# A change to a kernel

A Trainium2 kernel in raw Bass. Each change is traced through the code before it is run; then its result is given, and at the end why.

## The inputs

From the reference program:

~~~python
D_MODEL = 1024
BATCH = 1
SEQ = 256
DEPTH = 2
MEM_LEN = 256
HEAD_DIM = 64
POOL_WINDOWS = (2, 4, 8, 16)
POOL_WIDTH = D_MODEL // 4
POOL_GROUP = POOL_WIDTH // len(POOL_WINDOWS)
DSA_HEADS = 8
DSA_WIDTH = DSA_HEADS * HEAD_DIM
DSA_PATTERNS = ((128, 1), (512, 4), (2048, 16))
DSA_BLOCK = 128
MEM_HEADS = 4
MEM_WIDTH = MEM_HEADS * HEAD_DIM
MIX_WIDTH = POOL_WIDTH + DSA_WIDTH + MEM_WIDTH
IN_WIDTH = POOL_WIDTH + 3 * DSA_WIDTH + MEM_WIDTH
SPLITS = (POOL_WIDTH, POOL_WIDTH + DSA_WIDTH, POOL_WIDTH + 2 * DSA_WIDTH, POOL_WIDTH + 3 * DSA_WIDTH)
ROPE_THETA = 500000.0
ROT_DIM = HEAD_DIM // 4
N_EXPERTS = 64
TOP_K = 8
N_GROUPS = 8
TOPK_GROUPS = 4
D_EXPERT = 256
D_SHARED = 256
ROUTED_SCALE = 2.5
MOE_BLOCK = 128
LN_EPS = 1e-5
DEEPNORM_ALPHA = (2 * DEPTH) ** 0.25
DEEPNORM_BETA = (8 * DEPTH) ** -0.25
kernel_name = "hybrid_pool_dilated_mem_moe_deepnorm"
F32 = jnp.float32
_drawn_inputs = setup_inputs
def setup_inputs(seed: int = 0) -> dict:
    key = jax.random.key(seed)
    ks = jax.random.split(key, 20)
    nrm = lambda k, shape, scale: jax.random.normal(k, shape, F32) * scale
    L, D, E = DEPTH, D_MODEL, N_EXPERTS
    return {
        "x": nrm(ks[0], (BATCH, SEQ, D), 1.0),
        "mem": nrm(ks[1], (BATCH, MEM_LEN, D), 1.0),
        "w_in": nrm(ks[2], (L, D, IN_WIDTH), D ** -0.5),
        "w_pool": nrm(ks[3], (L, len(POOL_WINDOWS), POOL_GROUP, POOL_GROUP), POOL_GROUP ** -0.5),
        "pool_scale": 1.0 + nrm(ks[4], (L, POOL_WIDTH), 0.1),
        "w_mem_kv": nrm(ks[5], (L, D, 2 * MEM_WIDTH), D ** -0.5),
        "w_out": nrm(ks[6], (L, MIX_WIDTH, D), MIX_WIDTH ** -0.5 * DEEPNORM_BETA),
        "ln1_g": 1.0 + nrm(ks[7], (L, D), 0.02),
        "ln1_b": nrm(ks[8], (L, D), 0.02),
        "w_router": nrm(ks[9], (L, D, E), D ** -0.5),
        "router_bias": nrm(ks[10], (L, E), 0.01),
        "w_gate": nrm(ks[11], (L, E, D, D_EXPERT), D ** -0.5),
        "w_up": nrm(ks[12], (L, E, D, D_EXPERT), D ** -0.5),
        "w_down": nrm(ks[13], (L, E, D_EXPERT, D), D_EXPERT ** -0.5 * DEEPNORM_BETA),
        "ws_gate": nrm(ks[14], (L, D, D_SHARED), D ** -0.5),
        "ws_up": nrm(ks[15], (L, D, D_SHARED), D ** -0.5),
        "ws_down": nrm(ks[16], (L, D_SHARED, D), D_SHARED ** -0.5 * DEEPNORM_BETA),
        "ln2_g": 1.0 + nrm(ks[17], (L, D), 0.02),
        "ln2_b": nrm(ks[18], (L, D), 0.02),
    }
def setup_inputs(seed=0):
    import zlib
    import numpy as np
    out = dict(_drawn_inputs(seed))
    spreads = {}
    factors = {}
    for name, (base, spread) in spreads.items():
        noise = np.random.default_rng([zlib.crc32(name.encode()), seed]).standard_normal(out[name].shape)
        drawn = base * np.exp(spread * noise) if base else spread * noise
        out[name] = __import__('jax').numpy.asarray(drawn.astype(out[name].dtype))
    for name, factor in factors.items():
        out[name] = (out[name] * factor).astype(out[name].dtype)
    return out
~~~

## The kernel

This version passes the check below. Parts that the changes do not touch are left out, as marked.

~~~python
from contextlib import ExitStack
import numpy as np
import concourse.bass as bass
from concourse import mybir
F32 = mybir.dt.float32
BF16 = mybir.dt.bfloat16
F32R = mybir.dt.float32r
I32 = mybir.dt.int32
ALU = mybir.AluOpType
ACT = mybir.ActivationFunctionType
AX = mybir.AxisListType
P = 128
DEPTH, D, S = 2, 1024, 256
NT = S // P
KD = D // P
# ... lines 16 to 22 left out
E, TOPK, GROUPS, TOP_GROUPS = 64, 8, 8, 4
F = 256
KF = F // P
SLOTS = 32
PAIRS = E // 2
SMALL_W = KD * E + E + 2 * HD + 2
# ... lines 29 to 32 left out
ROUNDS = P // SLOTS
ROUTED_SCALE = 2.5
ALPHA = float((2 * DEPTH) ** 0.25)
EPS = 1e-5
BIG = 1e30
# ... lines 38 to 45 stand in the diff
def constants():
    c = np.zeros((P, NCONST), np.float32)
    def put(name, v):
# ... lines 49 to 57 stand in the diff
    cos, sin = np.ones((P, S)), np.zeros((P, S))
    for h in range(0, P, HD):
        for d in range(ROT):
            cos[h + d] = np.cos(ang[:, d % half])
            sin[h + d] = np.sin(ang[:, d % half]) * (-1 if d < half else 1)
    put("cos", cos)
    put("sin", sin)
    qi, kj = np.arange(S)[:, None], np.arange(S)[None]
    m = np.zeros((S, S))
# ... lines 67 to 69 left out
    m = np.concatenate([m[:P, :P], m[P:]], axis=1)
    put("bias", np.where(m > 0, np.log(np.maximum(m, 1.0)) / SCALE, -BIG))
    s = np.arange(S)
    pool = np.zeros((S, len(WINDOWS), S), np.float32)
    for n, w in enumerate(WINDOWS):
        inside = (qi <= s[None]) & (qi > s[None] - w)
        pool[:, n] = inside / np.minimum(s + 1, w)[None] - (qi == s[None])
    pool = pool.reshape(NT, P, -1).transpose(1, 0, 2).reshape(P, -1)
    bits = np.concatenate([np.where(i < j, 0x3F80, 0), np.full((P, P), 0x3F80)], axis=1).astype(np.uint16)
    return c, bits.view(np.float32), np.ascontiguousarray(pool.astype(np.float32))
# ... lines 80 to 83 left out
def layer_fills(l):
# ... lines 85 to 89 left out
    f += [("raw0", 2), ("raw1", 3), ("raw2", 6), ("raw3", 7), ("v0", 0), ("v1", 1)]
    for c in range(HEAD_PAIRS):
        f += [(f"s{2 * c}", 4), (f"s{2 * c + 1}", 5)]
        f += {0: [("u", 2)], 1: [("qm", 3)], 2: [("pooled", 2)], 3: [("pmix", 3)],
# ... lines 94 to 100 stand in the diff
for _l in range(DEPTH):
    for _name, _b in layer_fills(_l):
        BANK_OF[_name] = _b
        ORDER[_l, _name] = _filled[_b]
        _filled[_b] += 1
CHUNKS = ["kv", "q", "k", "v", "uqm", "wo0", "wo1", "sgu"]
LAST_USE = ["vm", "raw1", "raw3", "v1", "qm", "wo2", "wo3", "sh1"]
# ... lines 108 to 111 left out
def build(nc, x, xt, first, memt, dense, shared_dn, small_w, ln1_g, ln1_b, w_gu, w_dn, ln2_g, ln2_b,
          consts, before_ones, pool_mat, out):
    with ExitStack() as ctx:
        def sb(name, shape, dt=F32):
            return ctx.enter_context(nc.sbuf_tensor(name, shape, dt))
        def sem(name):
            return ctx.enter_context(nc.semaphore(name))
        bank = [ctx.enter_context(nc.psum_tensor(f"bank{i}", [P, 512], F32)) for i in range(8)]
        acc = bank[0:4]
        G, H, Y = bank[4], bank[5], bank[6:8]
        slots = sb("slots", [P, 3, 3 * W_CHUNK])
        xs = sb("xs", [P, NT, D])
# ... lines 124 to 138 left out
        def part(n, dt=F32):
            v = low[:, off[0]:off[0] + n] if off[0] < YS_AT else high[:, off[0] - YS_AT:off[0] - YS_AT + n]
            off[0] += n
            assert off[0] <= YS_AT or off[0] - n >= YS_AT
            assert off[0] <= SCRATCH, off[0]
            return v if dt == F32 else v.bitcast(dt)
# ... lines 145 to 148 left out
        mixT = part(KD * S).rearrange("p (c s) -> p c s", s=S)
        vm = part(2 * S).rearrange("p (t n) -> p t n", t=2)
        uu = part(NT * 256).rearrange("p (t n) -> p t n", t=NT)
        pooledT = uu.rearrange("p t n -> p (t n)").rearrange("p (c s) -> p c s", s=S)
        raw = part(2 * 512).rearrange("p (b n) -> p b n", b=2)
        off[0] -= 2 * 512
        probs = [part(2 * 3 * P).rearrange("p (h n) -> p h n", h=2) for _ in range(2)]
        probs += [qkT[:, 4 * c:4 * c + 4, :].rearrange("p (h c) s -> p h (c s)", h=2) for c in range(2)]
        pT = part(2 * 512).rearrange("p (h n) -> p h n", h=2)
# ... lines 158 to 162 left out
        xsp = part(NT * 3 * D // 2, BF16).rearrange("p (t s d) -> p t s d", t=NT, s=3)
        xres = part(NT * D).rearrange("p (t d) -> p t d", t=NT)
        off[0] -= NT * D
        hT = part(2 * F)
        w3 = part(NT * E * 3 // 2, BF16).rearrange("p (t e s) -> p t e s", t=NT, s=3)
        off[0] += D - 2 * F - NT * E * 3 // 2
        xg_odd = part(KD * 2 * P)
        off[0] += 2 * D + 2 * P
        hh = part(2 * F).rearrange("p (t n) -> p t n", t=NT)
        sg = part(2 * F).rearrange("p (t n) -> p t n", t=NT)
        sel = part(2 * NT * P // 2, BF16).rearrange("p (b t c) -> p b t c", b=2, t=NT)
        pos = part(NT * E)
        off[0] = NT * 3 * D // 2 + D + KD * 2 * P
        sig = part(NT * E)
        biased = part(NT * E)
        masked = part(NT * E)
        chosen = part(NT * E)
        wts = part(NT * E)
        wres = part(NT * E)
# ... lines 182 to 190 stand in the diff
        assert off[0] <= YS_AT + 2 * D
        counts_i = sb("counts_i", [P, 1], I32)
        sdn = sb("sdn", [P, KF * D])
        xg = [v.rearrange("p (k r e s) -> p k r e s", k=KD, r=2, e=2)
# ... lines 195 to 199 left out
        wr = sw[:, 0:KD * E].rearrange("p (k e) -> p k e", k=KD)
        rb = sw[:, KD * E:KD * E + E]
        wp = sw[:, KD * E + E:KD * E + E + 2 * HD].rearrange("p (j d) -> p j d", j=2)
# ... lines 203 to 205 left out
        def cc(name):
            return cst[:, CONSTS[name][0]:CONSTS[name][1]]
        ident = cc("ident")
# ... lines 209 to 214 left out
        mv = small[:, 32:36].rearrange("p (t n) -> p t n", t=NT)
        rstd = small[:, 36:38]
        stats = small[:, 38:62].rearrange("p (t h n) -> p t h n", t=NT, h=2)
# ... lines 218 to 220 left out
        cntf = small[:, 68:69]
        unread = small[:, 69:70]
        varp = small[:, 70:72]
        full = [sem(f"bank{i}_full") for i in range(8)]
        read = [sem(f"bank{i}_read") for i in range(8)]
# ... lines 226 to 240 left out
        var_rd = sem("var_rd")
# ... lines 242 to 244 left out
        chosen_rd = sem("chosen_rd")
        route_rd = sem("route_rd")
        sd_in = sem("sd_in")
        w3_rd = sem("w3_rd")
        split_hi = sem("split_hi")
        split_rs = sem("split_rs")
        split_rd = sem("split_rd")
        ssilu = sem("ssilu")
# ... lines 253 to 256 left out
        class Pass:
            def __init__(self, tag):
                self.sel_rd = sem(f"{tag}_sel_rd")
                self.g_full = sem(f"{tag}_g_full")
# ... lines 261 to 278 left out
        def stand_alone(eng):
            eng.sem_inc(carried, 1)
# ... lines 281 to 286 left out
        def read_at(l, name):
            return read[BANK_OF[name]], ORDER[l, name] + 2
# ... lines 289 to 323 left out
        def _(sp):
# ... lines 325 to 337 left out
            def norms(l, g_, b_):
                sp.dma_start(lng, g_.rearrange("l (o d) -> l o d", o=1)[l].to_broadcast([P, D])).then_inc(ln_in, 16)
                sp.dma_start(lnb, b_.rearrange("l (o d) -> l o d", o=1)[l].to_broadcast([P, D])).then_inc(ln_in, 16)
# ... lines 341 to 357 left out
            for l in range(DEPTH):
# ... lines 359 to 362 left out
                for i in range(4 if l == 0 else 0):
                    a, z = i * 3 * 512, (i + 1) * 3 * 512
                    sp.dma_start(slots[:, 1, a:z], first[:, a:z]).then_inc(first_in[i], 16)
# ... lines 366 to 386 left out
                if l == 0:
                    sp.dma_start(xs[:], x[0].rearrange("(t p) d -> p t d", p=P)).then_inc(x_in, 16)
# ... lines 389 to 401 left out
                sp.wait_ge(*full_at(l, "wo2"))
                load_dn(main, l, 2, 2)
                sp.wait_ge(*full_at(l, "wo3"))
# ... lines 405 to 407 left out
                sp.wait_ge(*full_at(l, "sh1"))
                load_gu(main, l, 2, 2, (1,))
                run(main, l, l, None)
                with sp.If(count_in[sp.engine, l] > SLOTS):
# ... lines 412 to 415 left out
            for t, a, z in ((0, 0, D), (1, 0, D // 2), (1, D // 2, D)):
# ... lines 417 to 420 left out
                sp.dma_start(out[0, t * P:(t + 1) * P, a:z], xs[:, t, a:z]).then_inc(out_done, 16)
            sp.wait_ge(out_done, 16 * 3)
        @block.tensor
        def _(pe):
            def fill(l, name):
                pe.wait_ge(*free_at(l, name))
                return bank[BANK_OF[name]]
            def filled(l, name, ins):
                ins.then_inc(full[BANK_OF[name]], 1)
# ... lines 430 to 443 stand in the diff
                    stand_alone(pe)
                gb = G[:].bitcast(BF16)
                half = sel[:, q // 2 % 2, :, 64 * (q % 2):64 * (q % 2) + 64]
                for t in range(NT):
                    pe.transpose(gb[64 * t:64 * t + 64, 0:P], half[:, t, :], identb[:])
                for t in range(NT):
                    wq = w3[:, t].rearrange("p (r e) s -> p r (e s)", e=2)
                    m = pe.matmul(G[64 * t:64 * t + 64, 256:262], half[:, t, :], wq[:, q, :],
                                  start=True, stop=True)
                m.then_inc(ps.selT_ps, 1)
            def combine(ps, n, b, half):
                pe.wait_ge(ps.lo_rd, 2 * n + half + 1)
                for s in range(2):
                    for t in range(NT):
                        m = pe.matmul(acc[2 * t + half][:, :], selT[64 * t:64 * t + 64, b, :],
                                      ysp[64 * t:64 * t + 64, s, half * 512:(half + 1) * 512],
                                      start=False, stop=False, skip_group_check=True)
                if half:
                    m.then_inc(ps.comb, 1)
            def shared_turn(l, t):
                o = fill(l, f"shT{t}")
                pe.wait_ge(*read_at(l, f"sh{t}"))
                for kc in range(KF):
                    m = pe.transpose(o[:, kc * P:(kc + 1) * P], hh[:, t, kc::KF], ident)
# ... lines 468 to 474 stand in the diff
                o = fill(l, name)
                for kc in range(KF):
                    m = pe.matmul(o[:, :], shared_hT[:, (2 * t + kc) * P:(2 * t + kc + 1) * P],
                                  wd[:, kc, half * 512:(half + 1) * 512],
                                  start=kc == 0, stop=kc == KF - 1, skip_group_check=True)
                filled(l, name, m)
            def run(ps, l, turn, round_):
                base = turn * PAIRS
# ... lines 483 to 493 stand in the diff
                    filling = B + 1 < BLOCKS
                    fills = first_fill + 4 * B + 4 + 2 * j
                    if j == 0:
                        pe.wait_ge(ps.g_sb, first_fill + 4 * B + (4 if B else 2))
                    pe.wait_ge(ps.w_in[0][g], (turn * USES[g] + use) * 16 + 16)
                    if not first:
# ... lines 500 to 510 left out
                    if filling:
                        if j == 0:
                            pe.wait_ge(ps.sel_rd, first_block + B + 2)
                        for i in range(2):
                            if not first:
                                pe.wait_ge(ps.lo_rd, 2 * n - 1 + i)
# ... lines 517 to 522 stand in the diff
                    m.then_inc(ps.hT_ps, 1)
                    if not first:
                        if filling:
                            combine(ps, n - 1, 1 - b, 0)
# ... lines 527 to 529 left out
                    for half in range(2):
                        if filling:
                            pe.wait_ge(ps.g_sb, fills + half + 1)
                        elif not first:
                            pe.wait_ge(ps.lo_rd, 2 * n - 1 + half)
                        for kc in range(KF):
                            for t in range(NT):
                                for a in range(2):
                                    r0 = 64 * t + 32 * a
                                    m = pe.matmul(Y[half][r0:r0 + 32, :], hT[:, kc * P + 64 * a + 32 * t:kc * P + 64 * a + 32 * t + 32],
                                                  DN[g][:, a, kc, half * 512:(half + 1) * 512],
# ... lines 541 to 545 left out
                pairs_of_pass(base, body, 0, (lambda: load_count(pe, l)) if round_ is None else None)
                for half in range(2):
                    combine(ps, base + PAIRS - 1, 1, half)
            within = ExitStack()
            more_rounds(pe, run)
            for l in range(DEPTH):
# ... lines 552 to 587 left out
                else:
# ... lines 589 to 596 left out
                    for g in range(4):
                        pe.wait_ge(*read_at(l, f"xTa{g}"))
# ... lines 599 to 635 left out
                def pool_tokens():
                    pe.wait_ge(*read_at(l, "u"))
# ... lines 638 to 645 left out
                def pool_channels():
                    pe.wait_ge(*read_at(l, "pooled"))
# ... lines 648 to 655 left out
                def project(i, ks):
                    name, t, half = f"wo{i}", i // 2, i % 2
                    w = W[2 if half == 0 else 0]
                    if not any(j == i for j, _ in begun):
                        chunk_wait(l, 5 + half)
                        fill(l, name)
                    o = bank[BANK_OF[name]]
                    for k in ks:
                        pe.wait_ge(*read_at(l, "pmix" if k < 2 else f"o{k - 2}"))
                        first = not any(j == i for j, _ in begun)
                        begun.add((i, k))
                        m = pe.matmul(o[:, :], mixT[:, k, t * P:(t + 1) * P], w[:, k, :],
                                      start=first, stop=k == KD - 1, skip_group_check=True)
                    if k == KD - 1:
                        filled(l, name, m)
# ... lines 671 to 697 left out
                def outputs(c):
                    o = fill(l, f"o{c}")
                    for h in range(2):
                        pe.wait_ge(*read_at(l, f"pT{2 * c + h}"))
# ... lines 702 to 725 left out
                for name in ("v0", "v1"):
                    pe.wait_ge(*read_at(l, name))
# ... lines 728 to 738 left out
                for name in ("qm", "kmT", "vm") + (() if l else ("kmT1", "vm1")):
                    pe.wait_ge(*read_at(l, name))
# ... lines 741 to 743 left out
                project(0, [2, 3, 4, 5])
                project(1, [2, 3, 4, 5])
                turn_probs(4)
                scores(5)
                project(0, [0, 1])
                project(1, [0, 1])
                outputs(4)
                turn_probs(5)
                project(0, [6])
                project(1, [6])
                outputs(5)
                project(2, [0, 1])
# ... lines 756 to 762 stand in the diff
                        name = f"xTb{2 * t + j}"
                        o = fill(l, name)
                        for kk in range(4):
                            m = pe.transpose(o[:, kk * P:(kk + 1) * P], xs[:, t, 4 * j + kk::KD], ident)
                        filled(l, name, m)
                def router(t):
                    for j in range(2):
                        pe.wait_ge(*read_at(l, f"xTb{2 * t + j}"))
                    o = fill(l, f"logit{t}")
                    for k in range(KD):
                        m = pe.matmul(o[:, 0:E], xT[:, k, t * P:(t + 1) * P], wr[:, k, :],
                                      start=k == 0, stop=k == KD - 1)
                    filled(l, f"logit{t}", m)
                def shared_up(t, ks):
                    if ks[0] == 0:
                        fill(l, f"sh{t}")
                    o = bank[BANK_OF[f"sh{t}"]]
                    for k in ks:
                        m = pe.matmul(o[:, :], xT[:, k, t * P:(t + 1) * P], W[1][:, k, :],
                                      start=k == 0, stop=k == KD - 1)
# ... lines 783 to 798 stand in the diff
                for t in range(NT):
                    pe.matmul(o[:, t * E:(t + 1) * E], beforeb, ch[t], start=True, stop=True)
# ... lines 801 to 812 stand in the diff
        def _(act):
            def copy(out_, in_, **kw):
                return act.activation(out_, in_, ACT.Copy, **kw)
            def take(l, name):
                act.wait_ge(*full_at(l, name))
# ... lines 818 to 823 stand in the diff
                def g_quarter(B, quarter, src):
                    act.wait_ge(ps.g_full, first_fill + 4 * B + quarter + 1)
                    dst = xg[B % 2][:, 2 * quarter:2 * quarter + 2].rearrange("p k r e s -> p (k r e s)")
# ... lines 827 to 832 stand in the diff
                    if q // 2 + 1 < BLOCKS:
                        for f in range(2):
                            g_quarter(q // 2 + 1, 2 * (q % 2) + f, Y[f])
                    act.wait_ge(ps.selT_sb, n + 1)
                    for half in range(2):
                        act.wait_ge(ps.y_full, 2 * n + half + 1)
                        copy(ysp[:, 0, half * 512:(half + 1) * 512], Y[half][:, :], scale=wslot[:, b:b + 1])\
                            .then_inc(ps.hi_rd, 1)
                pairs_of_pass(base, body, 0, (lambda: load_count(act, l)) if round_ is None else None)
# ... lines 842 to 845 left out
            for l in range(DEPTH):
# ... lines 847 to 850 left out
                if l == 0:
                    for j in range(2):
                        name = f"kmT{j or ''}"
                        copy(kmT[:, j, :], take(l, name)[:, 0:S]).then_inc(read[BANK_OF[name]], 1)
                    for t in range(2):
                        name = f"vm{t or ''}"
                        copy(vm[:, t, :], take(l, name)[:, 0:256]).then_inc(read[BANK_OF[name]], 1)
# ... lines 858 to 860 left out
                if l:
                    for g in (0, 1, 2):
                        t, j = g // 2, g % 2
                        copy(xT[:, 4 * j:4 * j + 4, t * P:(t + 1) * P],
                             take(l, f"xTa{g}")[:, :].rearrange("p (k s) -> p k s", k=4)).then_inc(read[BANK_OF[f"xTa{g}"]], 1)
# ... lines 866 to 869 left out
                def exps(c):
                    i = c % 2
                    for h in range(2):
# ... lines 873 to 883 left out
                        m.then_inc(*((exp_rd, 1) if c < DSA_PAIRS else (read[BANK_OF[f"s{u}"]], 1)))
                def turned(c):
# ... lines 886 to 888 left out
                    for h in range(2):
                        name = f"pT{2 * c + h}"
                        s_ = take(l, name)
                        copy(pT[:, h, 0:w], s_[:, 0:w]).then_inc(read[BANK_OF[name]], 1)
                def heads_out(c):
                    name = f"o{c}"
                    copy(mixT[:, 2 + c, :], take(l, name)[:, 0:S]).then_inc(read[BANK_OF[name]], 1)
# ... lines 896 to 917 left out
                def split(t, part):
                    if part == 0:
                        act.wait_ge(*x_at(l, 0, t))
                        copy(xsp[:, t, 0, :], xs[:, t, :]).then_inc(split_hi, 1)
                    else:
                        act.wait_ge(split_rs, 2 * l + t + 1)
                        copy(xsp[:, t, 1, :], xres[:, t, :]).then_inc(split_hi, 1)
                def turned_tile(t):
                    for j in range(2):
                        name = f"xTb{2 * t + j}"
                        copy(xT[:, 4 * j:4 * j + 4, t * P:(t + 1) * P],
                             take(l, name)[:, :].rearrange("p (k s) -> p k s", k=4)).then_inc(read[BANK_OF[name]], 1)
                def exp_logits(t):
                    name = f"logit{t}"
                    act.activation(sig[:, t * E:(t + 1) * E], take(l, name)[:, 0:E], ACT.Exp, scale=-1.0)\
                        .then_inc(read[BANK_OF[name]], 1)
# ... lines 934 to 952 stand in the diff
        def _(dve):
            dve.memset(small[:], 0.0)
            dve.memset(power[:], -0.5).then_inc(power_set, 1)
            for s_ in [*read, x_ready]:
                dve.sem_inc(s_, 1)
            dve.wait_ge(const_in, 32)
            dve.tensor_copy(identb[:], ident).then_inc(setup_done, 1)
            links = [0]
            def link(ins):
                links[0] += 1
                ins.then_inc(dve_link, 1)
                dve.wait_ge(dve_link, links[0])
            def take(l, name):
                dve.wait_ge(*full_at(l, name))
# ... lines 967 to 982 stand in the diff
                v = xs[:, t, :]
                link(dve.scalar_tensor_tensor(v, v, mv[:, t, 0:1], lng, ALU.subtract, ALU.mult))
                if l == DEPTH - 1 and i == 1 and t == NT - 1:
                    for h, done in ((0, half_ready), (1, x_ready)):
                        a, z = h * D // 2, (h + 1) * D // 2
                        dve.scalar_tensor_tensor(v[:, a:z], v[:, a:z], rstd[:, t:t + 1], lnb[:, a:z], ALU.mult, ALU.add)\
                            .then_inc(done, 1)
# ... lines 990 to 999 stand in the diff
                    return v[:, t * n:(t + 1) * n]
                chosen_, sig_, wts_, wres_ = map(tile, (chosen, sig, wts, wres))
                link(dve.tensor_tensor_reduce(wts_, chosen_, sig_, 1.0, 0.0, ALU.mult, ALU.add, wsum[:, t:t + 1]))
                link(dve.reciprocal(wrec[:, t:t + 1], wsum[:, t:t + 1]))
                link(dve.tensor_scalar(wts_, wts_, wrec[:, t:t + 1], ROUTED_SCALE, ALU.mult, ALU.mult))
                part3 = [w3[:, t, :, s_] for s_ in range(3)]
                link(dve.tensor_copy(part3[0], wts_))
                link(dve.tensor_tensor(wres_, wts_, part3[0], ALU.subtract))
                link(dve.tensor_copy(part3[1], wres_))
# ... lines 1009 to 1017 stand in the diff
                    dve.tensor_scalar(pos, pos, -float(SLOTS), None, ALU.add).then_inc(ps.pos_rd, 1)
                    dve.wait_ge(ps.pos_rd, round_ + 1)
                slots = cc("slot").unsqueeze(1).to_broadcast([P, 4, SLOTS])
                posv = pos.rearrange("p (t e) -> p t e", t=NT)
                def build_sel(B):
                    for t in range(NT):
                        m = dve.tensor_tensor(sel[:, B % 2, t, :].rearrange("p (e c) -> p e c", e=4), slots,
                                              posv[:, t, 4 * B:4 * B + 4].unsqueeze(2).to_broadcast([P, 4, SLOTS]), ALU.is_equal)
                    m.then_inc(ps.sel_rd, 1)
                def take_selT(n, b):
                    dve.wait_ge(ps.selT_ps, n + 1)
                    dve.tensor_copy(selT[:, b, :], G[:].bitcast(BF16)[:, 0:P])
                    for t in range(NT):
                        for e in range(2):
                            r0 = 64 * t + 32 * e
                            m = dve.tensor_reduce(wslot[r0:r0 + 32, b:b + 1], G[r0:r0 + 32, 256 + 3 * e:259 + 3 * e],
                                                  AX.X, ALU.add)
# ... lines 1035 to 1045 stand in the diff
                    if q % 2 == 0 and q // 2 + 1 < BLOCKS:
                        if not first:
                            dve.wait_ge(ps.selT_ps, n)
                        build_sel(q // 2 + 1)
                    dve.wait_ge(ps.silu_rd, n + 1)
                    dve.tensor_tensor(hh[:, 0, :], sg[:, 0, :], H[:, F:2 * F], ALU.mult).then_inc(ps.h_rd, 1)
                    dve.wait_ge(ps.hT_ps, n + 1)
                    dve.tensor_copy(hT[:, 0:F], H[:, 0:F]).then_inc(ps.hT_sb, 1)
                    dve.wait_ge(ps.selT_sb, n + 1)
                    if not first:
                        dve.wait_ge(ps.lo_rd, 2 * n)
                    for half in range(2):
                        dve.wait_ge(ps.hi_rd, 2 * n + half + 1)
                        dve.scalar_tensor_tensor(ysp[:, 1, half * 512:(half + 1) * 512], Y[half][:, :], wslot[:, b:b + 1],
                                                 ysp[:, 0, half * 512:(half + 1) * 512].bitcast(F32), ALU.mult, ALU.subtract)\
# ... lines 1061 to 1063 left out
                pairs_of_pass(base, body, 0, (lambda: load_count(dve, l)) if round_ is None else None)
                if round_ is not None:
                    dve.wait_ge(ps.comb, base + PAIRS)
            def last_norm(l):
                dve.wait_ge(main.comb, l * PAIRS + PAIRS)
                for t in range(NT):
                    residual_stats(l, 1, t, (f"acc{2 * t}", f"acc{2 * t + 1}"))
# ... lines 1071 to 1074 left out
            for l in range(DEPTH):
                begin(dve, l, within)
                if l:
                    last_norm(l - 1)
                    t, j = 1, 1
                    dve.tensor_copy(xT[:, 4 * j:4 * j + 4, t * P:(t + 1) * P],
                                    take(l, "xTa3")[:, :].rearrange("p (k s) -> p k s", k=4)).then_inc(read[BANK_OF["xTa3"]], 1)
                cos2 = cc("cos").unsqueeze(1).to_broadcast([P, 2, S])
                sin2 = cc("sin").unsqueeze(1).to_broadcast([P, 2, S])
                for i in range(4):
                    dve.wait_ge(*read_at(l, f"raw{i}"))
# ... lines 1086 to 1092 left out
                    dve.tensor_tensor(dst, dst, rt2, ALU.add).then_inc(qk_sb, 1)
                def pool_scaled():
# ... lines 1095 to 1098 left out
                    m.then_inc(read[BANK_OF["pmix"]], 1)
                def maxima(c):
# ... lines 1101 to 1104 left out
                    for h in range(2):
# ... lines 1106 to 1108 left out
                        if c < DSA_PAIRS:
                            for t, a, z in ((0, 0, P), (1, P, 3 * P)):
                                m = dve.tensor_tensor_reduce(prob_of(c)[:, h, a:z], o[:, a:z], cc("bias")[:, a:z], 1.0, -3e38,
                                                             ALU.add, ALU.max, mx_[:, t:t + 1])
                            m.then_inc(read[BANK_OF[f"s{u}"]], 1)
                            dve.wait_ge(*read_at(l, f"s{u}"))
                        else:
                            link(dve.tensor_reduce(mx_, o[:, :].rearrange("p (t s) -> p t s", t=NT), AX.X, ALU.max))
                        dve.tensor_scalar(negm[i][:, 2 * h:2 * h + 2], mx_, -SCALE, None, ALU.mult).then_inc(negm_rd, 1)
                def normalise(c):
                    i = c % 2
                    cuts = ((0, 0, P), (1, P, 3 * P)) if c < DSA_PAIRS else ((0, 0, S), (1, S, 2 * S))
                    for h in range(2):
# ... lines 1122 to 1124 left out
                        else:
                            dve.wait_ge(*read_at(l, f"s{u}"))
                        r_ = rden[i][:, 2 * h:2 * h + 2]
                        link(dve.reciprocal(r_, den[i][:, 2 * h:2 * h + 2]))
                        for t, a, z in cuts:
                            m = dve.tensor_scalar(prob_of(c)[:, h, a:z], prob_of(c)[:, h, a:z], r_[:, t:t + 1], None, ALU.mult)
# ... lines 1131 to 1142 left out
                normalise(4)
                maxima(5)
                normalise(5)
                if l == 0:
# ... lines 1147 to 1158 stand in the diff
                    link(dve.tensor_tensor(biased_, sig_, rb, ALU.add))
                    stand_alone(dve)
                    for j in range(GROUPS):
                        m = dve.max(g8_[:, 8 * j:8 * j + 8], biased_[:, 8 * j:8 * j + 8])
# ... lines 1163 to 1205 stand in the diff
        @block.gpsimd
        def _(pool):
            for l in range(DEPTH):
                for i in range(2):
                    for t in range(NT):
                        n = 4 * l + 2 * i + t + 1
                        pool.wait_ge(var_rd, n)
                        pool.tensor_scalar(varp[:, t:t + 1], mv[:, t, 1:2], EPS, None, ALU.add).then_inc(varp_rd, 1)
                        pool.wait_ge(varp_rd, n)
                        pool.tensor_tensor(rstd[:, t:t + 1], varp[:, t:t + 1], power[:, 0:1], ALU.pow).then_inc(rstd_rd, 1)
def kernel(**inputs):
# ... lines 1217 to 1219 left out
    a = {n: np.asarray(v) for n, v in inputs.items()}
    def by_row(w, parts):
        return w.reshape(DEPTH, P, KD, w.shape[-1])[..., parts].reshape(DEPTH, P, -1)
    w_in, cols = a["w_in"], np.arange(a["w_in"].shape[-1])
# ... lines 1224 to 1226 left out
    chunks += [by_row(w_in, np.concatenate([cols[0:POOL_W], cols[qm0:]]))]
    w_out = a["w_out"].reshape(DEPTH, KD, P, D).transpose(0, 2, 1, 3)
    chunks += [w_out[..., 512 * i:512 * i + 512].reshape(DEPTH, P, -1) for i in range(2)]
    chunks += [by_row(np.concatenate([a["ws_gate"], a["ws_up"]], axis=-1), slice(None))]
    groups = a["w_pool"].reshape(DEPTH, 2, 2, HD, HD).transpose(0, 2, 3, 1, 4).reshape(DEPTH, P, 2 * HD)
    scale = a["pool_scale"].reshape(DEPTH, 2, P).transpose(0, 2, 1)
    bias = np.repeat(a["router_bias"][:, None, :], P, axis=1)
    gate, up = [a[n].reshape(DEPTH * PAIRS, 2, P, KD, F) for n in ("w_gate", "w_up")]
    gate_up = np.stack([gate, up], axis=2).transpose(0, 3, 4, 1, 2, 5).reshape(DEPTH * PAIRS, P, -1)
    down = a["w_down"].reshape(DEPTH * PAIRS, 2, P, KF * D).transpose(0, 2, 1, 3).reshape(DEPTH * PAIRS, P, -1)
    consts, before_ones, pool_mat = constants()
    first = np.concatenate([a["mem"][0].T.reshape(P, 4, 2 * S), chunks[0][0].reshape(P, 4, 2 * 512)], axis=2).reshape(P, -1)
# ... lines 1239 to 1253 left out
~~~

## The check

Each version is built for the chip and then run in the instruction-level simulator with its race detector on. The run must end, and the outputs must be finite and agree with the reference within bounds. A version can fail by a data race, a semaphore race, a deadlock, NaN or inf, wrong values, a read of memory that it has not written, or a refusal by the build. The simulator fills memory that was never written with NaN and refuses most reads of bytes that still belong to an earlier tile. The race detector takes semaphore waits and drains, with what follows from them, as order. Queue order serves between TensorE's matmuls and transposes, except in the row-tile case below; on another engine it does not order a compute instruction's write after an earlier compute instruction's read, whatever the distance. It also counts as data races, when nothing orders them, two engines on one PSUM bank and 32-partition quadrant, reads included; two matmuls from different row tiles of one tiling mode into one bank and quadrant; and two Pool instructions in which different Q7 cores both read or both write the same 16 partitions, the cores being counted from each operand's start partition. A wait on an engine's compute instruction covers its earlier compute instructions. Most reads of SBUF or PSUM bytes last written under another tensor's name are refused, padding included.

## Change 1, to the kernel above

~~~diff
--- before.py
+++ after.py
@@ -38,8 +38,7 @@
 GONE = -3e38
 CONSTS = {}
 _at = 0
-for _n, _w in (("ident", P), ("slot", SLOTS), ("tri", GROUPS * GROUPS),
-               ("cos", S), ("sin", S), ("bias", 3 * P)):
+for _n, _w in (("ident", P), ("slot", SLOTS), ("cos", S), ("sin", S), ("bias", 3 * P)):
     CONSTS[_n] = (_at, _at + _w)
     _at += _w
 NCONST = _at
@@ -49,9 +48,7 @@
         c[:, CONSTS[name][0]:CONSTS[name][1]] = v
     i, j = np.arange(P)[:, None], np.arange(P)[None]
     put("ident", i == j)
-    put("slot", np.arange(SLOTS)[None])
-    g = np.arange(GROUPS)
-    put("tri", (g[None, :] < g[:, None]).reshape(1, -1))
+    put("slot", 1 + np.arange(SLOTS)[None])
     half = ROT // 2
     inv = np.float32(500000.0) ** (-np.arange(0, ROT, 2, dtype=np.float32) / np.float32(ROT))
     ang = np.arange(S, dtype=np.float32)[:, None] * inv[None]
@@ -94,7 +91,7 @@
               4: [("wo0", 2), ("wo1", 3)]}.get(c, [])
         f += [(f"pT{2 * c}", 6), (f"pT{2 * c + 1}", 7), (f"o{c}", c % 2 if c < 4 else 0)]
     f += [("wo2", 1), ("xTb0", 6), ("xTb1", 7), ("wo3", 4), ("logit0", 0), ("sh0", 2), ("xTb2", 6), ("xTb3", 7)]
-    f += [("logit1", 1), ("sh1", 3), ("shT0", 6), ("cum", 0), ("shT1", 7)]
+    f += [("logit1", 1), ("sh1", 3), ("shT0", 6), ("cum", 0), ("shT1", 1)]
     return f + [(f"acc{i}", i) for i in range(4)]
 BANK_OF, ORDER = {}, {}
 _filled = [0] * 8
@@ -182,9 +179,7 @@
         chosenb = part(NT * E // 2, BF16)
         g8 = part(NT * GROUPS * 8)
         gs = part(NT * GROUPS)
-        cmp1 = part(GROUPS * GROUPS)
-        cmp2 = part(GROUPS * GROUPS)
-        rank = part(NT * GROUPS)
+        gtop = part(NT * 8)
         gneg = part(NT * GROUPS)
         top = part(NT * 8)
         shared_hT = part(2 * F)
@@ -430,14 +425,16 @@
             def chunk_wait(l, c, halves=(0, 1)):
                 for h in halves:
                     pe.wait_ge(chunk_in[c % 3][h], chunk_count(l, c))
+            def gather_rows(kk, t, quarter, buf, to):
+                for s in range(3):
+                    m = pe.matmul(to[:].rearrange("p (k x t c) -> p k x t c", k=2, x=4, t=NT)[:, kk, :, t, :],
+                                  xsp[:, t, s, 2 * quarter + kk::KD], sel[:, buf, t, :].rearrange("p (x c) -> p x c", x=4),
+                                  start=s == 0, stop=s == 2)
+                return m
             def gather(ps, quarter, buf, to):
                 for kk in range(2):
-                    k = 2 * quarter + kk
                     for t in range(NT):
-                        for s in range(3):
-                            m = pe.matmul(to[:].rearrange("p (k x t c) -> p k x t c", k=2, x=4, t=NT)[:, kk, :, t, :],
-                                          xsp[:, t, s, k::KD], sel[:, buf, t, :].rearrange("p (x c) -> p x c", x=4),
-                                          start=s == 0, stop=s == 2)
+                        m = gather_rows(kk, t, quarter, buf, to)
                 m.then_inc(ps.g_full, 1)
             def turn_sel(ps, q):
                 if ps is not main:
@@ -468,7 +465,7 @@
                 filled(l, f"shT{t}", m)
             def shared_down(l, t, half):
                 pe.wait_ge(*read_at(l, f"shT{t}"))
-                if t == 0 and half == 1:
+                if t == 0 and half == 0:
                     pe.wait_ge(sd_in, 16 * l + 16)
                 wd = sdn[:].rearrange("p (k n) -> p k n", k=KF)
                 name = f"acc{2 * t + half}"
@@ -483,11 +480,20 @@
                 first_block = turn * BLOCKS
                 first_fill = turn * 4 * BLOCKS
                 pe.wait_ge(ps.sel_rd, first_block + 1)
-                for f in range(4):
-                    gather(ps, f, 0, bank[4 + f])
+                for t in range(NT):
+                    if round_ is None:
+                        pe.wait_ge(split_rd, 2 * l + t + 1)
+                    for f in range(4):
+                        if round_ is None and t == 0 and f == 2:
+                            pe.wait_ge(*read_at(l, "shT0"))
+                        for kk in range(2):
+                            m = gather_rows(kk, t, f, 0, bank[4 + f])
+                        if t == NT - 1:
+                            m.then_inc(ps.g_full, 1)
+                if round_ is None:
+                    shared_turn(l, 1)
+                    pe.wait_ge(w3_rd, l + 1)
                 pe.wait_ge(ps.g_sb, first_fill + 1)
-                if round_ is None:
-                    pe.wait_ge(w3_rd, l + 1)
                 turn_sel(ps, 0)
                 def body(n, q, g, b, use, first, last):
                     B, j = q // 2, q % 2
@@ -517,6 +523,9 @@
                             gather(ps, 2 * j + i, (B + 1) % 2, Y[i])
                     elif not first:
                         combine(ps, n - 1, 1 - b, 0)
+                    if first and round_ is None:
+                        for i in range(4):
+                            shared_down(l, i // 2, i % 2)
                     pe.wait_ge(ps.h_rd, n + 1)
                     for kc in range(KF):
                         m = pe.transpose(H[:, kc * P:(kc + 1) * P], hh[:, 0, kc::KF], ident)
@@ -756,7 +765,7 @@
                 project(0, [7])
                 project(1, [7])
                 project(2, [2, 3, 4, 5, 6, 7])
-                project(3, [0, 1, 2, 3, 4, 5])
+                project(3, [0, 1, 2])
                 def turn_tile(t):
                     pe.wait_ge(*x_at(l, 0, t))
                     for j in range(2):
@@ -783,16 +792,15 @@
                     if ks[-1] == KD - 1:
                         filled(l, f"sh{t}", m)
                 turn_tile(0)
-                project(3, [6, 7])
+                project(3, [3, 4, 5, 6, 7])
                 router(0)
                 chunk_wait(l, 7)
-                shared_up(0, [0, 1, 2, 3, 4, 5])
+                shared_up(0, [0, 1, 2, 3])
                 turn_tile(1)
+                shared_up(0, [4, 5])
+                router(1)
                 shared_up(0, [6, 7])
-                router(1)
-                shared_up(1, [0, 1, 2, 3, 4, 5])
-                shared_turn(l, 0)
-                shared_up(1, [6, 7])
+                shared_up(1, [0, 1, 2, 3])
                 o = fill(l, "cum")
                 pe.wait_ge(chosen_rd, 2 * l + 2)
                 ch = [chosenb[:, t * E:(t + 1) * E] for t in range(NT)]
@@ -801,12 +809,8 @@
                 for t in range(NT):
                     m = pe.matmul(o[:, (NT + t) * E:(NT + t + 1) * E], onesb, ch[t], start=True, stop=True)
                 filled(l, "cum", m)
-                shared_down(l, 0, 1)
-                shared_turn(l, 1)
-                shared_down(l, 0, 0)
-                shared_down(l, 1, 0)
-                shared_down(l, 1, 1)
-                pe.wait_ge(split_rd, 2 * l + 2)
+                shared_up(1, [4, 5, 6, 7])
+                shared_turn(l, 0)
                 run(main, l, l, None)
                 branch(pe, l, within)
         @block.scalar
@@ -818,6 +822,9 @@
                 return bank[BANK_OF[name]]
             def evac(l, name, dst):
                 copy(dst, take(l, name)[:, :]).then_inc(read[BANK_OF[name]], 1)
+            def shared_turned(l, t):
+                copy(shared_hT[:, t * F:(t + 1) * F], take(l, f"shT{t}")[:, 0:F])\
+                    .then_inc(read[BANK_OF[f"shT{t}"]], 1)
             def run(ps, l, turn, round_):
                 base = turn * PAIRS
                 first_fill = turn * 4 * BLOCKS
@@ -827,6 +834,8 @@
                     copy(dst, src[:, :]).then_inc(ps.g_sb, 1)
                 for f in range(4):
                     g_quarter(0, f, bank[4 + f])
+                if round_ is None:
+                    shared_turned(l, 1)
                 def body(n, q, g, b, use, first, last):
                     act.wait_ge(ps.h_full, n + 1)
                     act.activation(sg[:, 0, :], H[:, 0:F], ACT.Silu).then_inc(ps.silu_rd, 1)
@@ -934,19 +943,18 @@
                 def shared_silu(t):
                     act.wait_ge(*full_at(l, f"sh{t}"))
                     act.activation(sg[:, t, :], bank[BANK_OF[f"sh{t}"]][:, 0:F], ACT.Silu).then_inc(ssilu, 1)
+                split(0, 0)
                 turned_tile(0)
-                split(0, 0)
+                split(0, 1)
                 exp_logits(0)
                 turned_tile(1)
                 split(1, 0)
                 exp_logits(1)
+                split(1, 1)
                 prepare(ACT.Silu)
-                split(0, 1)
-                for t in range(NT):
-                    shared_silu(t)
-                    copy(shared_hT[:, t * F:(t + 1) * F], take(l, f"shT{t}")[:, 0:F])\
-                        .then_inc(read[BANK_OF[f"shT{t}"]], 1)
-                split(1, 1)
+                shared_silu(0)
+                shared_turned(l, 0)
+                shared_silu(1)
                 run(main, l, l, None)
                 branch(act, l, within)
         @block.vector
@@ -967,16 +975,22 @@
                 return bank[BANK_OF[name]]
             def evac(l, name, dst):
                 dve.tensor_copy(dst, take(l, name)[:, :]).then_inc(read[BANK_OF[name]], 1)
+            def residual_half(l, i, t, h, name):
+                v = xs[:, t, h * 512:(h + 1) * 512]
+                dve.scalar_tensor_tensor(v, v, ALPHA, take(l, name)[:, :], ALU.mult, ALU.add)\
+                    .then_inc(read[BANK_OF[name]], 1)
+            def half_stats(l, t, h, name):
+                dve.wait_ge(*read_at(l, name))
+                return dve.bn_stats(stats[:, t, h, :], xs[:, t, h * 512:(h + 1) * 512])
+            def all_stats(t, m):
+                link(m)
+                dve.bn_aggr(mv[:, t, :], stats[:, t, :, :]).then_inc(var_rd, 1)
             def residual_stats(l, i, t, names):
                 for h in range(2):
-                    v = xs[:, t, h * 512:(h + 1) * 512]
-                    dve.scalar_tensor_tensor(v, v, ALPHA, take(l, names[h])[:, :], ALU.mult, ALU.add)\
-                        .then_inc(read[BANK_OF[names[h]]], 1)
+                    residual_half(l, i, t, h, names[h])
                 for h in range(2):
-                    dve.wait_ge(*read_at(l, names[h]))
-                    m = dve.bn_stats(stats[:, t, h, :], xs[:, t, h * 512:(h + 1) * 512])
-                link(m)
-                dve.bn_aggr(mv[:, t, :], stats[:, t, :, :]).then_inc(var_rd, 1)
+                    m = half_stats(l, t, h, names[h])
+                all_stats(t, m)
             def normalised(l, i, t):
                 dve.wait_ge(rstd_rd, 4 * l + 2 * i + t + 1)
                 dve.wait_ge(ln_in, 64 * l + 32 * i + 32)
@@ -990,10 +1004,10 @@
                 else:
                     dve.scalar_tensor_tensor(v, v, rstd[:, t:t + 1], lnb, ALU.mult, ALU.add).then_inc(x_ready, 1)
             def split_residual(l, t):
-                dve.wait_ge(split_hi, 4 * l + t + 1)
+                dve.wait_ge(split_hi, 4 * l + 2 * t + 1)
                 dve.tensor_tensor(xres[:, t, :], xs[:, t, :], xsp[:, t, 0, :], ALU.subtract).then_inc(split_rs, 1)
             def split_last(l, t):
-                dve.wait_ge(split_hi, 4 * l + 2 + t + 1)
+                dve.wait_ge(split_hi, 4 * l + 2 * t + 2)
                 dve.tensor_tensor(xsp[:, t, 2, :], xres[:, t, :], xsp[:, t, 1, :], ALU.subtract).then_inc(split_rd, 1)
             def weights(l, t):
                 def tile(v, n=E):
@@ -1009,9 +1023,15 @@
                 m = dve.tensor_tensor(part3[2], wres_, part3[1], ALU.subtract)
                 if t == NT - 1:
                     m.then_inc(w3_rd, 1)
+            def expert_outputs(l, t):
+                dve.wait_ge(ssilu, 2 * l + t + 1)
+                name = f"sh{t}"
+                dve.tensor_tensor(hh[:, t, :], sg[:, t, :], take(l, name)[:, F:2 * F], ALU.mult)\
+                    .then_inc(read[BANK_OF[name]], 1)
             def count_slots(l):
-                dve.wait_ge(*read_at(l, "cum"))
+                link(dve.tensor_reduce(cntf, bank[BANK_OF["cum"]][:, NT * E:2 * NT * E], AX.X, ALU.max))
                 dve.tensor_copy(counts_i[:], cntf).then_inc(route_rd, 1)
+                dve.sem_inc(read[BANK_OF["cum"]], 1)
             def run(ps, l, turn, round_):
                 base = turn * PAIRS
                 if round_ is not None:
@@ -1035,11 +1055,10 @@
                     m.then_inc(ps.selT_sb, 1)
                 build_sel(0)
                 if round_ is None:
-                    split_residual(l, 1)
-                    split_last(l, 0)
                     split_last(l, 1)
                     weights(l, 0)
                     weights(l, 1)
+                    expert_outputs(l, 1)
                     count_slots(l)
                 take_selT(base, 0)
                 def body(n, q, g, b, use, first, last):
@@ -1147,12 +1166,15 @@
                     dve.wait_ge(x_in, 16)
                 residual_stats(l, 0, 0, ("wo0", "wo1"))
                 normalised(l, 0, 0)
+                residual_half(l, 0, 1, 0, "wo2")
+                half_stats(l, 1, 0, "wo2")
                 split_residual(l, 0)
+                split_last(l, 0)
                 def choose(t):
                     def tile(v, n=E):
                         return v[:, t * n:(t + 1) * n]
                     sig_, biased_, masked_, chosen_ = map(tile, (sig, biased, masked, chosen))
-                    g8_, gs_, rank_, gneg_ = tile(g8, GROUPS * 8), tile(gs, GROUPS), tile(rank, GROUPS), tile(gneg, GROUPS)
+                    g8_, gs_, gtop_, gneg_ = tile(g8, GROUPS * 8), tile(gs, GROUPS), tile(gtop, 8), tile(gneg, GROUPS)
                     dve.wait_ge(*read_at(l, f"logit{t}"))
                     link(dve.tensor_scalar(sig_, sig_, 1.0, None, ALU.add))
                     link(dve.reciprocal(sig_, sig_))
@@ -1163,43 +1185,30 @@
                     link(m)
                     g8v = g8_.rearrange("p (j k) -> p j k", k=8)
                     link(dve.tensor_tensor(gs_, g8v[:, :, 0], g8v[:, :, 1], ALU.add))
-                    other = gs_.unsqueeze(1).to_broadcast([P, GROUPS, GROUPS])
-                    own = gs_.unsqueeze(2).to_broadcast([P, GROUPS, GROUPS])
-                    c1 = cmp1.rearrange("p (i j) -> p i j", j=GROUPS)
-                    c2 = cmp2.rearrange("p (i j) -> p i j", j=GROUPS)
-                    dve.tensor_tensor(c1, other, own, ALU.is_gt)
-                    link(dve.tensor_tensor(c2, other, own, ALU.is_equal))
-                    link(dve.tensor_tensor(cmp2, cmp2, cc("tri"), ALU.mult))
-                    link(dve.tensor_tensor(cmp1, cmp1, cmp2, ALU.add))
-                    link(dve.tensor_reduce(rank_, c1, AX.X, ALU.add))
-                    link(dve.tensor_scalar(rank_, rank_, float(TOP_GROUPS), None, ALU.is_lt))
-                    link(dve.tensor_scalar(gneg_, rank_, BIG, -BIG, ALU.mult, ALU.add))
-                    if t == 1:
-                        expert_outputs(0)
+                    stand_alone(dve)
+                    link(dve.max(gtop_, gs_))
+                    link(dve.memset(gtop_[:, TOP_GROUPS:], GONE))
+                    stand_alone(dve)
+                    link(dve.match_replace(gneg_, gtop_, gs_, GONE))
+                    link(dve.tensor_scalar(gneg_, gneg_, GONE / 2, -BIG, ALU.is_ge, ALU.mult))
                     b3 = biased_.rearrange("p (j k) -> p j k", k=8)
                     m3 = masked_.rearrange("p (j k) -> p j k", k=8)
-                    link(dve.tensor_tensor(m3, b3, rank_.unsqueeze(2).to_broadcast([P, GROUPS, 8]), ALU.mult))
-                    link(dve.tensor_tensor(m3, m3, gneg_.unsqueeze(2).to_broadcast([P, GROUPS, 8]), ALU.add))
+                    link(dve.tensor_tensor(m3, b3, gneg_.unsqueeze(2).to_broadcast([P, GROUPS, 8]), ALU.add))
                     stand_alone(dve)
                     link(dve.max(tile(top, 8), masked_))
                     stand_alone(dve)
                     link(dve.match_replace(chosen_, tile(top, 8), masked_, GONE))
+                    dve.tensor_scalar(tile(chosenb), chosen_, GONE / 2, None, ALU.is_lt).then_inc(chosen_rd, 1)
                     link(dve.tensor_scalar(chosen_, chosen_, GONE / 2, None, ALU.is_lt))
-                    dve.tensor_copy(tile(chosenb), chosen_).then_inc(chosen_rd, 1)
-                def expert_outputs(t):
-                    dve.wait_ge(ssilu, 2 * l + t + 1)
-                    name = f"sh{t}"
-                    dve.tensor_tensor(hh[:, t, :], sg[:, t, :], take(l, name)[:, F:2 * F], ALU.mult)\
-                        .then_inc(read[BANK_OF[name]], 1)
-                residual_stats(l, 0, 1, ("wo2", "wo3"))
+                residual_half(l, 0, 1, 1, "wo3")
+                all_stats(1, half_stats(l, 1, 1, "wo3"))
                 normalised(l, 0, 1)
                 choose(0)
+                split_residual(l, 1)
                 choose(1)
-                expert_outputs(1)
+                expert_outputs(l, 0)
                 o = take(l, "cum")
                 link(dve.scalar_tensor_tensor(pos, o[:, 0:NT * E], 1.0, chosen, ALU.add, ALU.mult))
-                dve.tensor_reduce(cntf, o[:, NT * E:2 * NT * E], AX.X, ALU.max).then_inc(read[BANK_OF["cum"]], 1)
-                link(dve.tensor_scalar(pos, pos, -1.0, None, ALU.add))
                 run(main, l, l, None)
                 branch(dve, l, within)
             last_norm(DEPTH - 1)
~~~

### Trace

1. Diff in order.
   - Constants: `tri` dropped, `slot` becomes 1..32.
   - Bank list: `shT1` moves from bank 7 to bank 1.
   - Scratch: `cmp1`, `cmp2` and `rank` (144 words) go, `gtop` (16 words) comes.
   - PE: `gather_rows`; `sd_in` wait moves to `shared_down(0,0)`; first gathers split by `t` on `split_rd`; `shared_turn(l,1)` moves into `run`; the four `shared_down` calls move into the first body; `project(3)` and `shared_up` slices are reordered.
   - ACT: `shared_turned`; the splits are reordered.
   - DVE: `residual_half`, `half_stats`, `all_stats`; new `split_hi` thresholds; `expert_outputs` moves; `count_slots` reduces `cum` and uses `sem_inc`; `choose` takes the top groups by `max` and `match_replace`, and writes `chosenb` before `chosen_`; the `pos` minus 1 is removed.

2. Does the slot shift keep the values? `pos` is (cum+1)*chosen, so the first token of an expert holds 1 and unchosen ones hold 0. `slot` is 1..32, so 0 matches nothing. A later round subtracts 32: position 33 becomes 1, earlier ones are at most 0. The numbers agree with the old 0-based form.

3. Group choice. `gs_` has 8 values. `max` sorts them into `gtop_`, and the memset puts -3e38 in entries 4..7. `match_replace` turns the top four into -3e38. `is_ge GONE/2` gives 0 for those and 1 for the rest, and times -1e30 that is the mask. Adding zero keeps `biased_`. Each of these instructions has a `link`. The values are right.

4. Split counters, l=0. ACT increments `split_hi` in the order (0,0), (0,1), (1,0), (1,1), giving 1, 2, 3, 4. DVE waits for 1 and 2 at t=0, and 3 and 4 at t=1. `split_rs` 1 and 2 match ACT's waits. DVE issues `split_residual(l,1)` before `choose(1)`, and ACT's `split(1,0)` comes before `exp_logits(1)`, so nothing waits in a circle. `split_rd` reaches 1, then 2, as the PE waits ask.

5. Can the earlier split overwrite `mixT`, which `project(3)` still reads? `xres[0]` covers words 3072..4095 if `xsp` begins at 0. The lines giving the start of `mixT` are left out, so this cannot be settled from print. `xres[1]` is written only after `wo3` has been consumed.

6. Initial gathers. Bank 6 waits for `read_at(l, "shT0")` before f=2. Bank 7's last occupant `xTb3` was awaited by `router(1)`. Bank 4's `wo3` was read by DVE before `build_sel`, which `sel_rd` covers. Each three-matmul group ends before another start in its bank, so the cleared bits do no harm; the Trainium skill's page on PSUM says that only bits are cleared, not data.

7. Bank 1: `logit1`, `shT1`, `acc1`. `fill(l,"shT1")` waits for the `logit1` read, and `fill` of `acc1` for ACT's `shT1` copy. Bank 0: `cum` is released by `dve.sem_inc`, a sequencer step. Could it fire early? The `link` on the reduce waits for its completion, and `pos` was linked as well, so both reads are over.

8. Progress into `run`. PE `shared_turn(l,0)` needs DVE `expert_outputs(l,0)`, which needs `ssilu` 1, which ACT gives after `sh0`. DVE then does `build_sel(0)`, `split_last(1)`, the weights and `expert_outputs(l,1)`. The last needs ACT's `shared_silu(1)`, which follows the `shT0` copy. PE then turns tile 1, ACT copies the four quarters and `shT1`, and `shared_down` can run in the first body. No cycle.

9. `shared_hT` read in the body: could `ysp` share its words? ACT's `ysp` write waits for `y_full`, raised by PE matmuls after the `shared_down` calls; DVE's write waits for `hi_rd`. That is ordered. Every `combine` also follows `shared_down`, so the accumulators are started first.

10. The end of `choose`, for t=0, covers columns 0..63 of `chosen`:
    - `link(dve.match_replace(chosen_, ...))` writes and waits.
    - `dve.tensor_scalar(tile(chosenb), chosen_, GONE / 2, None, ALU.is_lt).then_inc(chosen_rd, 1)` reads `chosen_`, with no wait after it.
    - `link(dve.tensor_scalar(chosen_, chosen_, GONE / 2, None, ALU.is_lt))` writes the same `chosen_` words.

    Is the write ordered after the first instruction's read? `link` attaches its increment to the second instruction and waits afterwards, so it places nothing between the two. `chosen_rd` is awaited only by PE. No `stand_alone` or drain lies between them, and the check's rule gives queue order no force on DVE for a write after an earlier read. The old code did the in-place compare first, linked it, and then copied to `chosenb`, so its only unfenced access was a final read.

    This pair is unordered in `choose(0)` and again in `choose(1)`, on every schedule.

11. Could the Vector engine's pipeline flush serve instead? The Trainium skill's page on VectorE calls the flush a start-to-start gap rather than a visibility fence. The detector takes only waits and drains with what follows from them, and neither is present. The pair stays a race even though the values would probably come out right.

12. Remaining DVE neighbours. `half_stats(l,1,0)` only reads `xs`, and the later in-place normalise follows a `link`. The memset of `gtop_` follows a link. `counts_i` reads a linked `cntf`. `shared_down(0,0)` is the first of the four calls and carries the `sd_in` wait. The new operands are legal: `max` over 8 elements, SBUF compares and a bf16 output.

13. Weighing: the arithmetic, counters and bank turns hold. The hidden scratch layout is only a possible concern. The certain finding is the unordered read and in-place write of `chosen_` on DVE, met first in layer 0's `choose(0)`. The forecast is a data race report.

Verdict before the run: it fails with a data race (chance of passing: 6 in 100).

### Result

The version passed the check. It also gave the right result on a Trainium2 chip.

## Why change 1 passed

A near version failed with a data race:

~~~text
PsumBankConflict: PSUM bank conflict (core 0): Activation READ(bank6) and the earlier PE WRITE(bank6) both use PSUM bank 6, partitions 0-31, and nothing orders them: the earlier instruction is PE instruction #348 and engine Activation is only synchronized with PE instructions through #330.
Prior Instruction I-8349 :  PE Matmult out=[dt.float32@bank6_set+256:[[512, 128], [64, 4], [1, 32]]] in=[dt.bfloat16@high_set+6656:[[7424, 128], [1, 128]], dt.bfloat16@low_set+2053:[[12288, 128], [8, 128]]] start_tensor_calc=False stop_tensor_calc=True tile_size=(128, 128) tile_position=(0, 0) 
[cut]
~~~

From that version to this one:

~~~diff
--- before.py
+++ after.py
@@ -485,4 +485,6 @@
                         pe.wait_ge(split_rd, 2 * l + t + 1)
                     for f in range(4):
+                        if round_ is None and t == 0 and f == 2:
+                            pe.wait_ge(*read_at(l, "shT0"))
                         for kk in range(2):
                             m = gather_rows(kk, t, f, 0, bank[4 + f])
~~~

The riskiest new place is the first gather. `shared_turn(l, 0)` leaves its result in bank 6 (`("shT0", 6)`), and ACT copies it out in `shared_turned(l, 0)`. PE then enters `run`, where `gather_rows(kk, t, f, 0, bank[4 + f])` with `f == 2` writes bank 6. The line that separates them is `pe.wait_ge(*read_at(l, "shT0"))`, met by the increment on ACT's copy.

The near version lacks exactly this wait. Its message names a PE matmul into `bank6_set+256` and an ACT read of bank 6, unordered. Offset 256 and stationary offset 2053 = 2*1024 + 5 fit `t == 0`, `kk == 1`, `s == 2`, quarter 2. The message does not print the ACT read, but the added wait is met only by ACT's `shT0` copy, and the version with that wait passed. The bank rule comes from the check, and the Trainium skill's PSUM page says the same of two engines on one bank and quadrant.

`shT1` now has bank 1, so the gathers in banks 4 to 7 can run before it. ACT's copy precedes its own `run`, so the wait cannot close a circle.

The `chosen_` pair was not reported. No printed line or message states why; likely the detector's record of reads does not hold the first read against an instruction that itself reads the same words. A version isolating it was not run.

The trace in hindsight. Step 10 went wrong, and steps 11 and 13 rested on it. It took `dve.tensor_scalar(tile(chosenb), chosen_, GONE / 2, None, ALU.is_lt).then_inc(chosen_rd, 1)` followed by the in-place `link(dve.tensor_scalar(chosen_, chosen_, GONE / 2, None, ALU.is_lt))` as a certain report. The program facts were right: no wait lies between. What was assumed is that the check's sentence on a write after an earlier read also catches a writer that reads the same words first. The run contradicts that reading; the print does not decide it, so certainty was unfounded.

Step 11 repeated the skill's words correctly, and its guess about the values agrees with the chip's right result; only its conclusion that the pair stays a race was unfounded. The stale results on the VectorE page are reads after writes. The page gives none for a write after a read, and it adds that a next op which is not held starts before the flush ends, so it does not settle this order.

Step 6 quoted the deciding wait correctly but omitted bank 5 from its list, and did not name ACT's copy as the access at stake.

To carry over. When early fills are moved ahead of a bank's last evacuation, match each written bank to the other engine's final read and the wait on it. Do not call an unfenced same-engine read followed by an in-place update of the same words on VectorE a certain race.
